# A change to a kernel

A Trainium2 kernel in Tile. Each change is traced through the code before it is run; then its result is given, and at the end why.

## The inputs

From the reference program:

~~~python
D_MODEL = 1024
BATCH = 1
SEQ = 512
DEPTH = 1
HEAD_DIM = 64
MIX_WIDTH = D_MODEL
FOX_WIDTH = MIX_WIDTH // 2
SB_WIDTH = MIX_WIDTH - FOX_WIDTH
N_FOX_HEADS = FOX_WIDTH // HEAD_DIM
N_SB_HEADS = SB_WIDTH // HEAD_DIM
IN_PROJ_WIDTH = 3 * FOX_WIDTH + 3 * SB_WIDTH + N_FOX_HEADS
Q_BLOCK = 128
N_MEM = 256
N_XATTN_HEADS = 4
XATTN_HEAD_DIM = D_MODEL // N_XATTN_HEADS
N_GROUPS = 4
EXPERTS_PER_GROUP = 4
N_EXPERTS = N_GROUPS * EXPERTS_PER_GROUP
TOP_K_IN_GROUP = 2
D_FF_EXPERT = D_MODEL // 4
EPS = 1e-6
kernel_name = "hymba_fox_stickbreak_hmoe_layer"
_drawn_inputs = setup_inputs
def setup_inputs(seed: int = 0) -> dict:
    key = jax.random.key(seed)
    ks = jax.random.split(key, 24)
    f32 = jnp.float32
    nrm = lambda k, shape, scale: jax.random.normal(k, shape, f32) * scale
    gain = lambda k, shape: 1.0 + 0.02 * jax.random.normal(k, shape, f32)
    L = DEPTH
    return {
        "x": jax.random.normal(ks[0], (BATCH, SEQ, D_MODEL), f32),
        "mem": jax.random.normal(ks[1], (BATCH, N_MEM, D_MODEL), f32),
        "norm_mix": gain(ks[2], (L, D_MODEL)),
        "w_in": nrm(ks[3], (L, D_MODEL, IN_PROJ_WIDTH), D_MODEL ** -0.5),
        "b_forget": 3.0 + 0.5 * jax.random.normal(ks[4], (L, N_FOX_HEADS), f32),
        "norm_fox_out": gain(ks[5], (L, FOX_WIDTH)),
        "norm_sb_out": gain(ks[6], (L, SB_WIDTH)),
        "w_out": nrm(ks[7], (L, MIX_WIDTH, D_MODEL), MIX_WIDTH ** -0.5),
        "norm_xattn": gain(ks[8], (L, D_MODEL)),
        "norm_mem": gain(ks[9], (L, D_MODEL)),
        "w_xq": nrm(ks[10], (L, D_MODEL, D_MODEL), D_MODEL ** -0.5),
        "w_xkv": nrm(ks[11], (L, D_MODEL, 2 * D_MODEL), D_MODEL ** -0.5),
        "w_xo": nrm(ks[12], (L, D_MODEL, D_MODEL), D_MODEL ** -0.5),
        "norm_ffn": gain(ks[13], (L, D_MODEL)),
        "w_router_group": nrm(ks[14], (L, D_MODEL, N_GROUPS), D_MODEL ** -0.5),
        "b_router_group": nrm(ks[15], (L, N_GROUPS), 0.01),
        "w_router_expert": nrm(ks[16], (L, D_MODEL, N_EXPERTS), D_MODEL ** -0.5),
        "b_router_expert": nrm(ks[17], (L, N_EXPERTS), 0.01),
        "w_exp_gate": nrm(ks[18], (L, N_EXPERTS, D_MODEL, D_FF_EXPERT), D_MODEL ** -0.5),
        "w_exp_up": nrm(ks[19], (L, N_EXPERTS, D_MODEL, D_FF_EXPERT), D_MODEL ** -0.5),
        "w_exp_down": nrm(ks[20], (L, N_EXPERTS, D_FF_EXPERT, D_MODEL), D_FF_EXPERT ** -0.5),
        "norm_final": gain(ks[21], (D_MODEL,)),
    }
def setup_inputs(seed=0):
    import zlib
    import numpy as np
    out = dict(_drawn_inputs(seed))
    spreads = {}
    factors = {'norm_fox_out': 3.122,
     'norm_sb_out': 3.081,
     'norm_xattn': 8.0,
     'norm_mem': 8.0,
     'norm_ffn': 2.87,
     'b_router_group': 64.0,
     'b_router_expert': 6.866,
     'norm_final': 7.56}
    for name, (base, spread) in spreads.items():
        noise = np.random.default_rng([zlib.crc32(name.encode()), seed]).standard_normal(out[name].shape)
        drawn = base * np.exp(spread * noise) if base else spread * noise
        out[name] = __import__('jax').numpy.asarray(drawn.astype(out[name].dtype))
    for name, factor in factors.items():
        out[name] = (out[name] * factor).astype(out[name].dtype)
    return out
~~~

## The kernel

This version passes the check below. Parts that the changes do not touch are left out, as marked.

~~~python
import itertools
from contextlib import ExitStack
import numpy as np
import concourse.bass as bass
import concourse.tile as tile
from concourse import mybir
from concourse.bass import ds
from concourse.masks import make_identity
F32 = mybir.dt.float32
F32R = mybir.dt.float32r
BF = mybir.dt.bfloat16
I32 = mybir.dt.int32
AF = mybir.ActivationFunctionType
OP = mybir.AluOpType
AX = mybir.AxisListType
PSUM = bass.MemoryType.PSUM
DRAM = bass.MemoryType.DRAM
S = 512
D = 1024
NT = 4
KT = 8
M = 256
HD = 64
NH = 8
XH = 4
NE = 16
FF = 256
CAP = 128
EPS = 1e-6
NEG = -1e30
LATE = NE - 2
def layer(ctx, tc, a, out, dbg=None):
# ... lines 33 to 41 left out
    def pool(c, name, bufs=1, space=None, side=None):
        kw = dict(name=name, bufs=bufs, reuse_waits="tile")
        if space is not None:
            kw["space"] = space
        if side is not None:
            kw["side"] = side
        return c.enter_context(tc.tile_pool(**kw))
# ... lines 49 to 53 left out
    W = {}
    def ring(**kinds):
        for kind, ps in kinds.items():
            W[kind] = itertools.cycle([(p, n) for p, n in ps for _ in range(n)])
    def wtile(kind, shape, dt):
        p, n = next(W[kind])
        return p.tile([128] + shape, dt, name=kind, bufs=n)
    def wload(src, shape):
        raw = wtile("w", shape, F32)
        o = 0
        for s in src:
            n = s.shape[-1]
            nc.sync.dma_start(raw[:, :, o:o + n], s)
            o += n
        return raw
    def wsplit(raw, shape):
        h = wtile("wh", shape, F32R)
        l = wtile("wl", shape, F32R)
        nc.scalar.copy(h, raw)
        nc.vector.tensor_sub(l, raw, h)
        return h, l
    def wget(src, shape):
        return wsplit(wload([src], shape), shape)
    def kmaj(w, cols):
        return w[:, cols].rearrange("(k p) c -> p k c", p=128)
    def rstd_of(ss, width):
        v = small.tile([128, 1], F32, name="rv")
        y = small.tile([128, 1], F32, name="ry")
        t = small.tile([128, 1], F32, name="rt")
        r = small.tile([128, 1], F32, name="rr")
        nc.scalar.activation(y, ss, AF.Ln, bias=eps, scale=1.0 / width)
        nc.scalar.activation(y, y, AF.Exp, scale=-0.5)
        nc.vector.tensor_scalar(v, ss, -0.5 / width, -0.5 * EPS, op0=OP.mult, op1=OP.add)
        nc.vector.scalar_tensor_tensor(t, y, y, v, op0=OP.mult, op1=OP.mult)
        nc.vector.scalar_tensor_tensor(r, t, 1.5, y, op0=OP.add, op1=OP.mult)
        return r
    def rms(wk, src, gain, dst, width):
        junk = wk.tile([128, D], BF, name="junk", bufs=1)
        ss = small.tile([128, 1], F32, name="ss")
        nc.scalar.activation(junk[:, :width], src, AF.Square, accum_out=ss)
        r = rstd_of(ss, width)
        nc.vector.scalar_tensor_tensor(dst, src, r, gain, op0=OP.mult, op1=OP.mult)
    def gain_bc(p, vec, width, bufs):
        g = p.tile([128, width], F32, name="gain", bufs=bufs)
        nc.gpsimd.dma_start(g, vec.partition_broadcast(128))
        return g
    def to_fm(ps, src, dh, dl, off, nk=8, k0=0):
        for half in range(nk // 4):
            pt = next(ps) if hasattr(ps, "__next__") else ps.tile([128, 4, 128], F32, name="tr")
            for j in range(4):
                k = half * 4 + j
                nc.tensor.transpose(pt[:, j, :], src[:, k * 128:(k + 1) * 128], ident)
            sl = (slice(None), slice(k0 + half * 4, k0 + half * 4 + 4), slice(off, off + 128))
            last = (nc.scalar.copy(dh[sl], pt), nc.vector.tensor_sub(dl[sl], pt, dh[sl]))
        return last
    def mm3(o, lhs, rhs, start, stop):
        (lh, ll), (rh, rl) = lhs, rhs
        nc.tensor.matmul(o, lh, rh, start=start, stop=False)
        nc.tensor.matmul(o, lh, rl, start=False, stop=False)
        nc.tensor.matmul(o, ll, rh, start=False, stop=stop)
    nc.scalar.preload_act_table_set("natural_log_exp_and_others")
    ident = consts.tile([128, 128], F32, name="ident")
    make_identity(nc, ident)
    eps = consts.tile([128, 1], F32, name="eps")
    nc.vector.memset(eps, EPS)
    identb = consts.tile([128, 128], BF, name="identb")
    nc.vector.tensor_copy(identb, ident)
    def affine(t, pattern, op, fill, base, cm):
        nc.gpsimd.affine_select(out=t, in_=t, pattern=pattern, compare_op=op,
                                fill=fill, base=base, channel_multiplier=cm)
    mark("ph1const")
    HO = hop.tile([128, NT, D], F32, name="HO")
# ... lines 126 to 130 left out
    negc = pc.tile([128, 128], BF, name="negc")
    nc.gpsimd.memset(negc, 0.0)
    affine(negc, [[1, 128]], OP.is_ge, NEG, 0, -1)
    negs = pc.tile([128, 128], BF, name="negs")
    nc.gpsimd.memset(negs, 0.0)
    affine(negs, [[1, 128]], OP.is_gt, NEG, 0, -1)
    tuneg = pc.tile([128, 512], F32, name="tuneg")
    nc.gpsimd.memset(tuneg, -1.0)
    affine(tuneg[:, 384:], [[-1, 128]], OP.is_ge, 0.0, 0, 1)
    one2 = pc.tile([2, S], F32, name="one2")
    nc.gpsimd.memset(one2, 1.0)
    vp = pool(c1, "vp", side="right")
    V = vp.tile([128, NT, D], F32, name="V")
    ps1 = ExitStack()
    pj = pool(ps1, "pj", bufs=2, space=PSUM)
    trp = pool(ps1, "trp", bufs=1, space=PSUM)
    zp = pool(ps1, "zp", bufs=1, space=PSUM)
    lgp = pool(ps1, "lgp", bufs=1, space=PSUM)
# ... lines 149 to 151 left out
    mh = mp.tile([128, KT, M], F32R, name="mh")
    ml = mp.tile([128, KT, M], F32R, name="ml")
    cu = ExitStack()
    up = pool(cu, "up", side="left")
    uh = up.tile([128, KT, S], F32R, name="uh")
    ul = up.tile([128, KT, S], F32R, name="ul")
    def three():
        while True:
            for p, n in ((trp, "tr"), (lgp, "lg"), (op_, "o4")):
                yield p.tile([128, 4, 128], F32, name=n)
    mark("norm")
    crow = pc.tile([64, S], F32R, name="crow")
    def forget(ff):
        fe = nw.tile([128, NT, 8], F32, name="fe", bufs=1)
# ... lines 166 to 168 left out
        lf = nw.tile([128, NT, 64], F32, name="lf", bufs=1)
# ... lines 170 to 172 left out
        cps = zp.tile([64, S], F32, name="Z", bufs=3)
# ... lines 174 to 176 left out
        ctmp = nw.tile([64, S], F32R, name="ctmp", bufs=1)
# ... lines 178 to 180 left out
    def v_load(g, c, only=None):
        lo = g * 1536 + 1024 + c * 256
        extra = g == 0 and c == 0
        raws = []
        for kh in (range(2) if only is None else (only,)):
            rows = w_in[kh * 512:(kh + 1) * 512, :].rearrange("(k p) c -> p k c", p=128)
            srcs = [rows[:, :, lo:lo + 256]] + ([rows[:, :, 3072:3080]] if extra else [])
            raws.append(wload(srcs, [4, 264 if extra else 256]))
        return raws
    def v_split(raws):
        return [wsplit(raw, list(raw.shape[1:])) for raw in raws]
    def v_tile(g, c, ws, t, ff=None):
        n = 264 if ff else 256
        tl = slice(t * 128, (t + 1) * 128)
        vps = pj.tile([128, n], F32, name="pj")
        for k in range(KT):
            h, l = ws[k // 4]
            mm3(vps, (uh[:, k, tl], ul[:, k, tl]), (h[:, k % 4, :], l[:, k % 4, :]),
                k == 0, k == KT - 1)
        nc.scalar.copy(V[:, t, g * 512 + c * 256:g * 512 + c * 256 + 256], vps[:, 0:256])
        if ff:
            nc.vector.tensor_add(ff[0][:, t, :], vps[:, 256:264], ff[1])
    def v_proj(g, c):
        extra = g == 0 and c == 0
        raws = v_load(g, c)
        with ExitStack() as after:
            for r in (done if extra else ()):
                after.enter_context(tc.issue_after(r.ins))
            ws = v_split(raws)
        if extra:
            bf = nw.tile([128, 8], F32, name="bf", bufs=1)
            nc.gpsimd.dma_start(bf, a["b_forget"][0].partition_broadcast(128))
            ff = nw.tile([128, NT, 8], F32, name="ff", bufs=1)
        for t in range(NT):
            v_tile(g, c, ws, t, (ff, bf) if extra else None)
        if extra:
            forget(ff)
    def qk_proj(g, p):
        res = []
        for which in range(2):
            lo = g * 1536 + which * 512 + p * 128
            h, l = wget(kmaj(w_in, slice(lo, lo + 128)), [KT, 128])
            ps = pj.tile([128, S], F32, name="pj")
            for k in range(KT):
                mm3(ps, (h[:, k, :], l[:, k, :]), (uh[:, k, :], ul[:, k, :]), k == 0, k == KT - 1)
            th = qk.tile([128, S], F32R, name="th", bufs=2)
            tl = qk.tile([128, S], F32R, name="tl", bufs=2)
            if which == 0:
                nc.scalar.activation(th, ps, AF.Copy, scale=0.125)
                nc.vector.scalar_tensor_tensor(tl, ps, 0.125, th, op0=OP.mult, op1=OP.subtract)
            else:
                nc.scalar.copy(th, ps)
                nc.vector.tensor_sub(tl, ps, th)
# ... lines 234 to 236 left out
        for hh in range(2):
            P = slice(hh * 64, hh * 64 + 64)
            QQ = qk.tile([128, S], F32R, name="QQ", bufs=6)
            KH = qk.tile([128, S], F32R, name="KH", bufs=6)
            parts = [(QQ, 0, qh[P, :]), (QQ, 64, ql[P, :]), (KH, 0, kh[P, :]), (KH, 64, kh[P, :])]
            if g:
                KL = qk.tile([128, S], F32R, name="KL", bufs=3)
                parts += [(KL, 0, kl[P, :]), (KL, 64, kl[P, :])]
                heads.append(((QQ, QQ), (KH, KL)))
            else:
                h = 2 * p + hh
                QX = qk.tile([66, S], F32R, name="QX", bufs=3)
                KX = qk.tile([66, S], F32R, name="KX", bufs=3)
# ... lines 250 to 252 left out
            for dst, o, src in parts:
                n = src.shape[0]
                src = src if src.dtype == F32 else src.bitcast(F32)
                nc.sync.dma_start(dst[o:o + n, :].bitcast(F32), src)
        return heads
    def av(o, i, pT, vcol):
        for s in range(i, NT):
            nc.tensor.matmul(o, pT[:, s - i, :], V[:, s, vcol:vcol + HD], start=s == i, stop=s == NT - 1)
    def transposed(p, w, copy):
        pt = trp.tile([128, NT, 128], F32, name="tr")
        for s in range(w // 128):
            nc.tensor.transpose(pt[:, s, :], p[:, s * 128:(s + 1) * 128], ident)
        pT = wk.tile([128, NT, 128], F32, name="pT", bufs=3)
        copy(pT[:, :w // 128, :], pt[:, :w // 128, :])
        return pT
    def fox_head(h, ops):
        Q, K = ops
        for i in range(NT):
# ... lines 271 to 273 left out
            lg = lgp.tile([128, S], F32, name="lg")
# ... lines 275 to 277 left out
            nm = small.tile([128, 1], F32, name="nm")
            nc.vector.reduce_max(nm, lg[:, :w], axis=AX.X, negate=True)
            p = wk.tile([128, S], F32, name="p", bufs=2)
            sm = small.tile([128, 1], F32, name="sm")
            nc.scalar.activation(p[:, :w], lg[:, :w], AF.Exp, bias=nm, scale=1.0, accum_out=sm)
            rs = small.tile([128, 1], F32, name="rs")
            nc.vector.reciprocal(rs, sm)
            pT = transposed(p, w, nc.vector.tensor_copy)
            o4 = op_.tile([128, HD], F32, name="o4")
            av(o4, i, pT, h * HD)
            nc.scalar.activation(HO[:, i, h * HD:(h + 1) * HD], o4, AF.Copy, scale=rs)
    def exp(o, src):
        nc.scalar.activation(o, src, AF.Exp)
    def sb_head(h, ops):
        Q, K = ops
        o4 = op_.tile([128, NT, HD], F32, name="o4")
        for blocks in ((0,), (1, 3), (2,)):
            z = zp.tile([128, 512], F32, name="Z", bufs=3)
# ... lines 296 to 305 left out
            e = wk.tile([128, 512], F32, name="sa", bufs=6)
# ... lines 307 to 310 left out
            c = wk.tile([128, 512], F32, name="sa", bufs=6)
# ... lines 312 to 325 left out
    g_mix = nw.tile([128, D], F32, name="gain", bufs=2)
# ... lines 327 to 332 left out
    for t in range(NT):
        if t:
            rms(nw, xts[t], g_mix, xts[t], D)
        else:
            junk = nw.tile([128, D], BF, name="junk", bufs=1)
            sh = small.tile([128, 2], F32, name="ssf")
            ss = small.tile([128, 1], F32, name="ss")
# ... lines 340 to 360 left out
    g_mem = nw.tile([128, D], F32, name="gain", bufs=2)
    nc.sync.dma_start(g_mem, a["norm_mem"][0].partition_broadcast(128))
    for t in range(2):
        xt = nw.tile([128, D], F32, name="mt", bufs=2)
# ... lines 365 to 389 left out
    kh_ = kmp.tile([128, KT, M], F32R, name="kmh")
    kl_ = kmp.tile([128, KT, M], F32R, name="kml")
    vm = kmp.tile([128, 2, D], F32, name="vm")
    for j2 in range(4):
        kps = pj.tile([128, 2, M], F32, name="pj")
# ... lines 395 to 403 left out
    def xv_weights(c):
        lo = D + c * 256
        return [wget(w_xkv[kh * 512:(kh + 1) * 512, lo:lo + 256].rearrange("(k p) c -> p k c", p=128), [4, 256])
                for kh in range(2)]
    def xv_proj(c, ws, ps, nm):
        vps = ps.tile([128, 2, 256], F32, name=nm)
        for t in range(2):
            tl = slice(t * 128, (t + 1) * 128)
            for k in range(KT):
                h, l = ws[k // 4]
                mm3(vps[:, t, :], (mh[:, k, tl], ml[:, k, tl]),
                    (h[:, k % 4, :], l[:, k % 4, :]), k == 0, k == KT - 1)
        nc.scalar.copy(vm[:, :, c * 256:(c + 1) * 256], vps)
# ... lines 417 to 422 left out
    pj = pool(ps2, "pj2", bufs=2, space=PSUM)
    trp = pool(ps2, "trp2", bufs=2, space=PSUM)
    lgp = pool(ps2, "lgp2", bufs=2, space=PSUM)
    wp2 = pool(cw, "wp2", side="right")
# ... lines 427 to 431 left out
    def fm_pair(p):
        return (p.tile([128, KT, S], F32R, name="fmh", bufs=1),
                p.tile([128, KT, S], F32R, name="fml", bufs=1))
    def token_major_proj(lhs, w, finish, then, ahead=None):
        lh, ll = lhs
        def unit(nh, kc):
            cs = slice(nh * 512, nh * 512 + 512)
            return wget(w[kc * 256:(kc + 1) * 256, cs].rearrange("(k p) c -> p k c", p=128), [2, 512])
        def mms(ps, t, kc, hl):
            h, l = hl
            tl = slice(t * 128, (t + 1) * 128)
            for kk in range(2):
                k = kc * 2 + kk
                mm3(ps, (lh[:, k, tl], ll[:, k, tl]), (h[:, kk, :], l[:, kk, :]), k == 0, k == KT - 1)
        pss = [pj.tile([128, 512], F32, name="pj" + "ab"[t % 2]) for t in range(NT)]
# ... lines 447 to 455 left out
        for t in range(NT):
            ps = pj.tile([128, 512], F32, name="pja")
# ... lines 458 to 463 left out
    g_mx = nw.tile([128, D], F32, name="gain", bufs=1)
    nc.gpsimd.dma_start(g_mx[:, 0:512], a["norm_fox_out"][0].partition_broadcast(128))
    nc.gpsimd.dma_start(g_mx[:, 512:1024], a["norm_sb_out"][0].partition_broadcast(128))
    for t in range(NT):
        u = fma.tile([128, D], F32, name="u", bufs=2)
        rms(nw, HO[:, t, 0:512], g_mx[:, 0:512], u[:, 0:512], 512)
        rms(nw, HO[:, t, 512:1024], g_mx[:, 512:1024], u[:, 512:1024], 512)
        to_fm(trp, u, mx[0], mx[1], t * 128)
    xv_proj(1, ws, lgp, "lg")
    def add_x(t, cs, ps):
        xr = fma.tile([128, 512], F32, name="xr", bufs=2)
        nc.sync.dma_start(xr, x2[t * 128:(t + 1) * 128, cs])
        nc.vector.tensor_add(HO[:, t, cs], ps, xr)
    ux = fm_pair(fmb)
    g_xa = gain_bc(nw, a["norm_xattn"][0], D, 1)
    def norm_xattn(t):
        u = fma.tile([128, D], F32, name="u", bufs=2)
        rms(nw, HO[:, t, :], g_xa, u, D)
        to_fm(trp, u, ux[0], ux[1], t * 128)
    mark("outproj")
    token_major_proj(mx, w_out, add_x, norm_xattn)
# ... lines 485 to 490 left out
    def look(h2, t):
        tl = slice(t * 128, (t + 1) * 128)
        lg = lgp.tile([128, 2, M], F32, name="lg")
# ... lines 494 to 498 left out
        nm = small.tile([128, 2], F32, name="nm2")
        nc.vector.reduce_max(nm, lg, axis=AX.X, negate=True)
        p = fma.tile([128, 2, M], F32, name="xp", bufs=2)
        sm = small.tile([128, 2], F32, name="sm2")
# ... lines 503 to 505 left out
        rs = small.tile([128, 2], F32, name="rs2")
# ... lines 507 to 509 left out
    def gathered(h2, t, p):
        tl = slice(t * 128, (t + 1) * 128)
        pt = trp.tile([128, 2, 2, 128], F32, name="tr")
# ... lines 513 to 515 left out
        pT = fma.tile([128, 2, 2, 128], F32, name="xpT", bufs=2)
        nc.vector.tensor_copy(pT, pt)
        ops = trp.tile([128, 4, 128], F32, name="tr")
# ... lines 519 to 529 left out
    for j in range(KT):
# ... lines 531 to 533 left out
        ps = pj.tile([128, S], F32, name="pj" + "ab"[j % 2])
# ... lines 535 to 549 left out
    NPRE = NEP + 3
    def esplit(raw, n):
        return wsplit(raw, [2, 512] if n % 6 < 4 else [1, D])
    def eslot(n, shape, dt):
        r = n % (NPRE + NEP2)
        p, bufs = (ep, NEP) if r < NEP else (wp, 3) if r < NPRE else (ep2[0], NEP2)
        return p.tile([128] + shape, dt, name="w", bufs=bufs)
    spare = iter(range(6 * NE, 12 * NE))
    def etile(shape, dt=F32):
        return eslot(next(spare), shape, dt)
    def eunit(n):
        e, u = divmod(n, 6)
        if u < 4:
# ... lines 563 to 565 left out
            shape = [2, 512]
        else:
            src = [a["w_exp_down"][0, e][(u - 4) * 128:(u - 3) * 128, :].unsqueeze(1)]
            shape = [1, D]
# ... lines 570 to 577 left out
    T = dram.tile([S, D], F32, name="T")
    Y = dram.tile([LATE * CAP + 1, D], F32, name="Y")
    G = dram.tile([S, NE], F32, name="G")
    zero8 = rt.tile([128, 8], F32, name="zero8")
    nc.gpsimd.memset(zero8, 0.0)
    nc.gpsimd.dma_start(Y[LATE * CAP:, :].rearrange("o (p c) -> (o p) c", p=128), zero8)
    grow = nw.tile([KT, 128], F32, name="gain", bufs=1)
    nc.gpsimd.dma_start(grow, a["norm_ffn"][0].rearrange("(k p) -> k p", p=128))
    gps = lgp.tile([128, KT], F32, name="lg")
    nc.tensor.transpose(gps, grow, ident[0:KT, 0:KT])
    gT = rp.tile([128, KT], F32, name="gT")
    nc.vector.tensor_copy(gT, gps)
    wr = rt.tile([128, KT, 20], F32, name="wr")
# ... lines 591 to 593 left out
    wra = rt.tile([128, KT, 64], F32R, name="wra")
    wrb = rt.tile([128, KT, 64], F32R, name="wrb")
# ... lines 596 to 601 left out
    both = rt.tile([64, 20], F32, name="both")
# ... lines 603 to 605 left out
    br = rt.tile([128, 20], F32, name="br")
    nc.gpsimd.dma_start(br[:, 0:4], a["b_router_group"][0].partition_broadcast(128))
    nc.gpsimd.dma_start(br[:, 4:20], a["b_router_expert"][0].partition_broadcast(128))
    R = rp.tile([128, NT, 20], F32, name="R")
    def rtile(shape, name, dt=F32):
        return rp.tile([128] + shape, dt, name=name)
    before = rt.tile([128, 4, 2, 4], F32, name="before")
# ... lines 613 to 615 left out
    picks = rt.tile([128, 5, 4], F32, name="picks")
# ... lines 617 to 621 left out
    iop = rp.tile([128, CAP], BF, name="iop")
    nc.gpsimd.iota(iop, pattern=[[1, CAP]], base=1, channel_multiplier=0,
                   allow_small_or_imprecise_dtypes=True)
    tokc = rp.tile([128, NT, 2], BF, name="tokc")
# ... lines 626 to 636 left out
    A = rtile([NT, NE], "A", BF)
    posm = rtile([NT, NE], "posm")
    rps = lgp.tile([64, NT, 128], F32, name="lg")
    def router_half(t, half):
        cs = slice(half * 512, half * 512 + 512)
        th = rt.tile([128, 4, 128], F32R, name="tfh", bufs=2)
        tl = rt.tile([128, 4, 128], F32R, name="tfl", bufs=2)
        to_fm(trp, HO[:, t, cs], th, tl, 0, nk=4)
        junk = nw.tile([128, D], BF, name="junk", bufs=1)
        nc.scalar.activation(junk[:, 0:512], HO[:, t, cs], AF.Square, accum_out=ss2[:, t, half:half + 1])
# ... lines 647 to 652 left out
    pps = lgp.tile([128, NT + 1, NE], F32, name="lg")
    pick = rt.tile([128, NT, CAP], F32, name="pick")
    def small_tile(w, name):
        return small.tile([128, w], F32, name=name)
    def route(t):
        rT = rt.tile([64, 128], F32, name="rT", bufs=2)
        W["rT"] = nc.scalar.copy(rT, rps[:, t, :])
        ss = small_tile(1, "ss")
        nc.vector.tensor_add(ss, ss2[:, t, 0:1], ss2[:, t, 1:2])
        r = rstd_of(ss, D)
        pt = trp.tile([128, 20], F32, name="tr")
        nc.tensor.matmul(pt, rT, both, start=True, stop=True)
        nc.vector.scalar_tensor_tensor(R[:, t, :], pt, r, br, op0=OP.mult, op1=OP.add)
        x = R[:, t, :].rearrange("p (s j) -> p s j", s=5)
        xi = x.unsqueeze(3).to_broadcast([128, 5, 4, 4])
        xj = x.unsqueeze(2).to_broadcast([128, 5, 4, 4])
        beat = rt.tile([128, 5, 4, 2, 4], F32, name="beat", bufs=2)
# ... lines 670 to 675 left out
        q = rt.tile([128, 5, 4], F32, name="q", bufs=2)
# ... lines 677 to 685 left out
        u = rt.tile([128, D], F32, name="un", bufs=1)
        nc.vector.scalar_tensor_tensor(u, HO[:, t, :], r, g_ff, op0=OP.mult, op1=OP.mult)
        nc.sync.dma_start(T[t * 128:(t + 1) * 128, :], u)
        W["pick"] = nc.vector.tensor_scalar(pick[:, t, :], iop, posm[:, t, 0:1], r, op0=OP.is_equal, op1=OP.mult)
    def picked(t):
        for k in range(KT):
            nc.tensor.matmul(xs[k // 4][:, k % 4, :], HO[:, t, k * 128:(k + 1) * 128], pick[:, t, :],
                             start=t == 0 and k % 4 == 0, stop=t == NT - 1, skip_group_check=True)
    def add_h(t, cs, ps):
        nc.vector.tensor_add(HO[:, t, cs], ps, HO[:, t, cs])
        router_half(t, cs.start // 512)
    pre = []
    def ahead():
        pre.extend(eunit(n) for n in range(NEP))
# ... lines 700 to 702 left out
    xs = [pj.tile([128, 4, 128], F32, name="pjb") for _ in range(2)]
# ... lines 704 to 708 left out
    cnt = rp.tile([128, NE], F32, name="cnt")
    nc.vector.tensor_copy(cnt, pps[:, NT, :])
    def token_lists(psp, nm, lo, hi):
        cols = range(lo, hi)
        ips = psp.tile([128, len(cols), 5], F32, name=nm)
        for n, c in enumerate(cols):
            oh = rp.tile([128, NT, CAP], BF, name="oh", bufs=2)
            for t in range(NT):
                nc.vector.tensor_scalar(oh[:, t, :], iop, posm[:, t, c:c + 1], None, op0=OP.is_equal)
                rhs = tokc[:, t, :] if c < LATE else tokw[:, t, c - LATE, :]
                nc.tensor.matmul(ips[:, n, 0:rhs.shape[-1]], oh[:, t, :], rhs, start=t == 0,
                                 stop=t == NT - 1)
        s = rp.tile([128, len(cols)], F32, name="lists", bufs=2)
        nc.vector.reduce_sum(s, ips[:, :, 0:2], axis=AX.X)
        done = nc.vector.tensor_copy(idx[:, lo:hi], s)
        if lo >= LATE:
            n = slice(lo - LATE, lo - LATE + 1)
            nc.vector.tensor_scalar(lidx[:, n], s, 1.0, None, op0=OP.add)
            nc.vector.reduce_sum(lw[:, n], ips[:, :, 2:5], axis=AX.X)
        return done
    tokw = rp.tile([128, NT, NE - LATE, 5], BF, name="tokw")
    lidx = rp.tile([128, NE - LATE], F32, name="lidx")
    lw = rp.tile([128, NE - LATE], F32, name="lw")
    idx = rp.tile([128, NE], I32, name="idx")
    cnti = rp.tile([128, NE + 1], I32, name="cnti")
    slots, places = [], []
    w1 = rp.tile([128, NT], F32, name="w1")
    w2 = rp.tile([128, NT], F32, name="w2")
    oh1 = rtile([NT, NE], "oh1")
    oh2 = rtile([NT, NE], "oh2")
    def gate_weights():
        gm = rtile([NT], "gm")
        nc.vector.reduce_max(gm, R[:, :, 0:4], axis=AX.X)
        nc.vector.scalar_tensor_tensor(oh1, rank[:, :, 1:5, :].rearrange("p t g e -> p t (g e)"), 0.0, A,
                                       op0=OP.is_equal, op1=OP.mult)
        ge = rtile([NT, 4], "ge")
        nc.vector.tensor_sub(ge, R[:, :, 0:4], gm.unsqueeze(2).to_broadcast([128, NT, 4]))
        nc.scalar.activation(ge, ge, AF.Exp)
        gs = rtile([NT], "gs")
        nc.vector.reduce_sum(gs, ge, axis=AX.X)
        gv = rtile([NT], "gv")
        nc.vector.reciprocal(gv, gs)
        nc.vector.tensor_sub(oh2, A, oh1)
        dm = rtile([NT], "dm")
        dl = rtile([NT, NE], "dl")
        nc.vector.tensor_sub(dl, oh2, oh1)
        nc.vector.tensor_mul(dl, dl, R[:, :, 4:20])
        nc.vector.reduce_sum(dm, dl, axis=AX.X)
        nc.scalar.activation(dm, dm, AF.Exp)
        dn = rtile([NT], "dn")
        nc.vector.tensor_scalar(dn, dm, 1.0, None, op0=OP.add)
        nc.vector.reciprocal(dn, dn)
        nc.vector.tensor_mul(w1, gv, dn)
        nc.vector.tensor_mul(w2, w1, dm)
        gate = [rtile([NT, NE], f"gate{n}") for n in range(2)]
        for x, oh, w in ((gate[0], oh1, w1), (gate[1], oh2, w2)):
            nc.vector.tensor_mul(x, oh, w.unsqueeze(2).to_broadcast([128, NT, NE]))
        nc.vector.tensor_add(gate[0], gate[0], gate[1])
        nc.sync.dma_start(G.rearrange("(t p) e -> p t e", p=128), gate[0])
        for n in range(NE - LATE):
            nc.vector.tensor_copy(tokw[:, :, n, 0:2], tokc)
        lt = gate[0][:, :, LATE:]
        for n in range(2, 5):
            nc.vector.tensor_copy(tokw[:, :, :, n], lt)
            if n < 4:
                nc.vector.tensor_sub(gate[1][:, :, LATE:], lt, tokw[:, :, :, n])
                lt = gate[1][:, :, LATE:]
    def slot_numbers():
        for n, oh in enumerate((oh1, oh2)):
            sl = rtile([NT, NE], "sl")
            pv = rtile([NT], f"pv{n}")
            ev = rtile([NT], f"ev{n}")
            nc.vector.tensor_mul(sl, posm, oh)
            nc.vector.reduce_sum(pv, sl, axis=AX.X)
            nc.vector.tensor_scalar(pv, pv, -1.0, None, op0=OP.add)
            nc.vector.tensor_mul(sl, oh, ebase.unsqueeze(1).to_broadcast([128, NT, NE]))
            nc.vector.reduce_sum(ev, sl, axis=AX.X)
            ok = rtile([NT], f"ok{n}")
            nc.vector.tensor_scalar(ok, pv, float(CAP), None, op0=OP.is_lt)
            nc.vector.scalar_tensor_tensor(ok, ev, float(LATE * CAP), ok, op0=OP.is_lt, op1=OP.mult)
            sf = rtile([NT], f"sf{n}")
            nc.vector.tensor_add(sf, pv, ev)
            nc.vector.scalar_tensor_tensor(sf, sf, float(-LATE * CAP), ok, op0=OP.add, op1=OP.mult)
            nc.vector.tensor_scalar(sf, sf, float(LATE * CAP), None, op0=OP.add)
            si = rp.tile([128, NT], I32, name=f"slot{n}")
            nc.vector.tensor_copy(si, sf)
            slots.append(si)
            places.append((pv, ev))
        cmax = rp.tile([128, 1], F32, name="cmax")
        nc.vector.reduce_max(cmax, cnt, axis=AX.X)
        nc.vector.tensor_copy(cnti[:, 0:NE], cnt)
        nc.vector.tensor_copy(cnti[:, NE:NE + 1], cmax)
    mark("lists")
    token_lists(lgp, "lg", 0, 1)
    c2.close()
    c3 = ExitStack()
    ep2[0] = pool(c3, "ep2", side="right")
    xp = pool(c3, "xp", side="right")
    def xtiles():
        return [xp.tile([128, KT, 128], F32R, name=n, bufs=2) for n in ("xh", "xl")]
    x = xtiles()
    xf = xp.tile([128, KT, 128], F32, name="y", bufs=2)
    for half in range(2):
        ks = slice(half * 4, half * 4 + 4)
        nc.vector.tensor_mul(xf[:, ks, :], xs[half], gT[:, ks].unsqueeze(2).to_broadcast([128, 4, 128]))
        nc.scalar.copy(x[0][:, ks, :], xf[:, ks, :])
        W["xl"] = nc.vector.tensor_sub(x[1][:, ks, :], xf[:, ks, :], x[0][:, ks, :])
    ps2.close()
    def overflow():
        Y2 = dram.tile([NE * 3 * CAP, D], F32, name="Y2")
        P2 = dram.tile([NE * 128, NT], F32, name="P2")
        wg = a["w_exp_gate"][0].rearrange("e d f -> (e d) f")
        wu = a["w_exp_up"][0].rearrange("e d f -> (e d) f")
        wd = a["w_exp_down"][0].rearrange("e f d -> (e f) d")
        most = nc.values_load(cnti[0:1, NE:NE + 1], min_val=0, max_val=S)
        with tc.If(most > CAP), ExitStack() as co:
            xo = pool(co, "xo", side="right")
            ps = pool(co, "ops", bufs=2, space=PSUM)
            zero = xo.tile([128, D], F32, name="zero")
            nc.vector.memset(zero, 0.0)
            oslots, ow = [], []
            for n, ((pv, ev), w) in enumerate(zip(places, (w1, w2))):
                wo = xo.tile([128, NT], F32, name=f"wo{n}")
                nc.vector.scalar_tensor_tensor(wo, pv, float(CAP), w, op0=OP.is_ge, op1=OP.mult)
                of = xo.tile([128, NT], F32, name=f"of{n}")
                nc.vector.tensor_scalar(of, pv, -float(CAP), 0.0, op0=OP.add, op1=OP.max)
                nc.vector.scalar_tensor_tensor(of, ev, 3.0, of, op0=OP.mult, op1=OP.add)
                oi = xo.tile([128, NT], I32, name=f"oslot{n}")
                nc.vector.tensor_copy(oi, of)
                oslots.append(oi)
                ow.append(wo)
            for e in range(NE):
                nc.sync.dma_start(P2[e * 128:(e + 1) * 128, :], posm[:, :, e])
            with tc.For_i(0, NE, 1) as e:
                pe = xo.tile([128, NT], F32, name="pe")
                nc.sync.dma_start(pe, P2[ds(e * 128, 128), :])
                for r in range(3):
                    n_e = nc.values_load(cnti[0:1, ds(e, 1)], min_val=0, max_val=S)
                    rows = Y2[ds(e * 3 * CAP + r * CAP, CAP), :]
                    with tc.If(n_e > CAP * (r + 1)) as more:
                        ior = xo.tile([128, CAP], F32, name="ior")
                        nc.vector.tensor_scalar(ior, iop, float(CAP * (r + 1)), None, op0=OP.add)
                        ips = ps.tile([128, 2], F32, name="ips", bufs=1)
                        for t in range(NT):
                            oh = xo.tile([128, CAP], BF, name="ooh", bufs=2)
                            nc.vector.tensor_scalar(oh, ior, pe[:, t:t + 1], None, op0=OP.is_equal)
                            nc.tensor.matmul(ips, oh, tokc[:, t, :], start=t == 0, stop=t == NT - 1)
                        sl = xo.tile([128, 1], F32, name="osl")
                        nc.vector.reduce_sum(sl, ips, axis=AX.X)
                        oidx = xo.tile([128, 1], I32, name="oidx")
                        nc.vector.tensor_copy(oidx, sl)
                        xe = xo.tile([128, D], F32, name="oxe")
                        nc.gpsimd.indirect_dma_start(
                            out=xe, out_offset=None, in_=T[:, :],
                            in_offset=bass.IndirectOffsetOnAxis(ap=oidx[:, :1], axis=0))
                        xT = xo.tile([128, KT, 128], F32, name="oxT")
                        for half in range(2):
                            pt = ps.tile([128, 4, 128], F32, name="opt")
                            for j in range(4):
                                k = half * 4 + j
                                nc.tensor.transpose(pt[:, j, :], xe[:, k * 128:(k + 1) * 128], ident)
                            nc.scalar.copy(xT[:, half * 4:half * 4 + 4, :], pt)
                        gu = ps.tile([128, 2 * FF], F32, name="ogu", bufs=1)
                        for c in range(4):
                            w = xo.tile([128, 2, 2 * FF], F32, name="ow", bufs=1)
                            for o, src in ((0, wg), (FF, wu)):
                                nc.sync.dma_start(w[:, :, o:o + FF],
                                                  src[ds(e * D + c * 256, 256), :].rearrange(
                                                      "(k p) f -> p k f", p=128))
                            for kk in range(2):
                                k = c * 2 + kk
                                nc.tensor.matmul(gu, xT[:, k, :], w[:, kk, :], start=k == 0,
                                                 stop=k == KT - 1)
                        sg = xo.tile([128, FF], F32, name="osg")
                        nc.scalar.activation(sg, gu[:, 0:FF], AF.Silu)
                        nc.vector.tensor_mul(sg, gu[:, FF:2 * FF], sg)
                        pt = ps.tile([128, 4, 128], F32, name="opt")
                        for f in range(2):
                            nc.tensor.transpose(pt[:, f, :], sg[:, f * 128:(f + 1) * 128], ident)
                        hT = xo.tile([128, 2, 128], F32, name="ohT")
                        nc.scalar.copy(hT, pt[:, 0:2, :])
                        wdt = xo.tile([128, 2, D], F32, name="owd")
                        nc.sync.dma_start(wdt, wd[ds(e * FF, FF), :].rearrange(
                            "(f p) d -> p f d", p=128))
                        y = xo.tile([128, D], F32, name="oy")
                        for nh in range(2):
                            cs = slice(nh * 512, nh * 512 + 512)
                            dp = ps.tile([128, 512], F32, name="odn")
                            for f in range(2):
                                nc.tensor.matmul(dp, hT[:, f, :], wdt[:, f, cs], start=f == 0,
                                                 stop=f == 1)
                            nc.scalar.copy(y[:, cs], dp)
                        nc.sync.dma_start(rows, y)
                    with more.Else():
                        nc.sync.dma_start(rows, zero)
            for t in range(NT):
                for n in range(2):
                    g = xo.tile([128, D], F32, name="oxe")
                    nc.gpsimd.indirect_dma_start(
                        out=g, out_offset=None, in_=Y2[:, :],
                        in_offset=bass.IndirectOffsetOnAxis(ap=oslots[n][:, t:t + 1], axis=0))
                    nc.vector.scalar_tensor_tensor(HO[:, t, :], g, ow[n][:, t:t + 1], HO[:, t, :],
                                                   op0=OP.mult, op1=OP.add)
            g_fin = gain_bc(xo, a["norm_final"], D, 1)
            for t in range(NT):
                ot = xo.tile([128, D], F32, name="oxe")
                rms(xo, HO[:, t, :], g_fin, ot, D)
                nc.sync.dma_start(out[t * 128:(t + 1) * 128, :], ot)
    xes = {}
    def gather(e):
        xe = xp.tile([128, D], F32, name="xe", bufs=3)
        nc.gpsimd.indirect_dma_start(out=xe, out_offset=None, in_=T[:, :],
                                     in_offset=bass.IndirectOffsetOnAxis(ap=idx[:, e:e + 1], axis=0))
        xes[e] = xe
    mark("experts")
    ps3 = ExitStack()
    gup = pool(ps3, "gup", bufs=2, space=PSUM)
    trp = pool(ps3, "trp3", bufs=2, space=PSUM)
    dnp = pool(ps3, "dnp", bufs=4, space=PSUM)
    raws, ylate = {}, []
    sws = {}
    def slot_weights(e):
        sw = xp.tile([128, NE], F32, name="sw", bufs=3)
        nc.gpsimd.indirect_dma_start(out=sw, out_offset=None, in_=G[:, :],
                                     in_offset=bass.IndirectOffsetOnAxis(ap=idx[:, e:e + 1], axis=0))
        sws[e] = sw[:, e:e + 1]
    def head(e):
        for n in range(6 * e, 6 * e + 6):
            raws[n] = pre[n] if n < NPRE else eunit(n)
        if e == 0:
            return
        x = xtiles()
        to_fm(trp, xes[e], *x, 0)
        if e + 2 < NE:
            gather(e + 2)
        if e < LATE - 1:
            slot_weights(e + 1)
        return x
    def gate_up(e, x):
        xh, xl = x
        gu = gup.tile([128, 2 * FF], F32, name="gu")
        for c in range(4):
            n = 6 * e + c
            with ExitStack() as after:
                for r in gates.get(n, ()):
                    after.enter_context(tc.issue_after(r.ins))
                h, l = esplit(raws[n], n)
            for kk in range(2):
                k = c * 2 + kk
                mm3(gu, (xh[:, k, :], xl[:, k, :]), (h[:, kk, :], l[:, kk, :]), k == 0, k == KT - 1)
        return gu
    head(0)
    gates = {n: (W["rT"], W["pick" if n < 1 else "xl"]) for n in range(4)}
    token_lists(trp, "tr", 1, 4)
    gather(1)
    gather(2)
    gate_weights()
    slot_weights(0)
    slot_weights(1)
    for e in range(NE):
        xn = head(e + 1) if e + 1 < NE else None
        gu = gate_up(e, x)
        x = xn
        if e + 4 < NE:
            token_lists(trp, "tr", e + 4, e + 5)
        if e == 2:
            slot_numbers()
        sg = xp.tile([128, FF], F32, name="sg", bufs=1)
        silu = nc.scalar.activation(sg, gu[:, 0:FF], AF.Silu)
        hid = xp.tile([128, FF], F32, name="hid", bufs=1)
        nc.vector.tensor_mul(hid, gu[:, FF:2 * FF], sg)
        pt = trp.tile([128, 4, 128], F32, name="tr")
        for f in range(2):
            nc.tensor.transpose(pt[:, f, :], hid[:, f * 128:(f + 1) * 128], ident)
        hh = xp.tile([128, 128], F32R, name="hh", bufs=2)
        hl = xp.tile([128, 128], F32R, name="hl", bufs=2)
        hf = xp.tile([128, 128], F32, name="hf", bufs=2)
        nc.scalar.copy(hh, pt[:, 0, :])
        nc.vector.tensor_copy(hf, pt[:, 1, :])
        nc.vector.tensor_sub(hl, pt[:, 0, :], hh)
        n = 6 * e + 4
        dh, dl = esplit(raws[n], n)
        late = e >= LATE
        if late:
            y = [etile([2, 512], F32R) for _ in range(2)]
            ylate.append(y)
        else:
            y = xp.tile([128, D], F32, name="y", bufs=2)
        for nh in range(2):
            cs = slice(nh * 512, nh * 512 + 512)
            dp = dnp.tile([128, 512], F32, name="dn")
            mm3(dp, (hh, hl), (dh[:, 0, cs], dl[:, 0, cs]), True, False)
            nc.tensor.matmul(dp, hf, raws[n + 1][:, 0, cs], start=False, stop=True)
            if late:
                w = lw[:, e - LATE:e - LATE + 1]
                nc.scalar.activation(y[0][:, nh, :], dp, AF.Copy, scale=w)
                nc.vector.scalar_tensor_tensor(y[1][:, nh, :], dp, w, y[0][:, nh, :],
                                               op0=OP.mult, op1=OP.subtract)
            else:
                nc.scalar.activation(y[:, cs], dp, AF.Copy, scale=sws[e])
        if not late:
            nc.sync.dma_start(Y[e * CAP:(e + 1) * CAP, :], y)
        if e == LATE:
            for n in range(2):
                for t in range(NT):
                    nc.gpsimd.indirect_dma_start(
                        out=HO[:, t, :], out_offset=None, in_=Y[:, :],
                        in_offset=bass.IndirectOffsetOnAxis(ap=slots[n][:, t:t + 1], axis=0),
                        compute_op=OP.add)
    with tc.issue_after(silu.ins):
        nc.scalar.preload_act_table_set("natural_log_exp_and_others")
    mark("combine")
    g_fin = etile([D])
    nc.gpsimd.dma_start(g_fin, a["norm_final"].partition_broadcast(128))
    P = etile([NE - LATE, NT, 128], F32R)
    for n in range(NE - LATE):
        for t in range(NT):
            nc.vector.tensor_scalar(P[:, n, t, :], iop, float(t * 128), lidx[:, n:n + 1],
                                    op0=OP.add, op1=OP.is_equal)
    junk = etile([2, 512], F32)
    for t in range(NT):
        ss = small.tile([128, 2], F32, name="ssf")
        for nh in range(2):
            cs = slice(nh * 512, nh * 512 + 512)
            cp = dnp.tile([128, 512], F32, name="dn")
            for n in range(NE - LATE):
                for part in range(2):
                    nc.tensor.matmul(cp, P[:, n, t, :], ylate[n][part][:, nh, :],
                                     start=n == 0 and part == 0, stop=n == 1 and part == 1)
            nc.vector.tensor_add(HO[:, t, cs], cp, HO[:, t, cs])
            nc.scalar.activation(junk[:, nh, :], HO[:, t, cs], AF.Square, accum_out=ss[:, nh:nh + 1])
        st = small.tile([128, 1], F32, name="ss")
        nc.vector.tensor_add(st, ss[:, 0:1], ss[:, 1:2])
        r = rstd_of(st, D)
        ot = etile([2, 512])
        for nh in range(2):
            cs = slice(nh * 512, nh * 512 + 512)
            nc.vector.scalar_tensor_tensor(ot[:, nh, :], HO[:, t, cs], r, g_fin[:, cs],
                                           op0=OP.mult, op1=OP.mult)
            nc.sync.dma_start(out[t * 128:(t + 1) * 128, cs], ot[:, nh, :])
    c3.close()
    cw.close()
    ps3.close()
    overflow()
_INS = ["x", "mem", "norm_mix", "w_in", "b_forget", "norm_fox_out", "norm_sb_out", "w_out",
        "norm_xattn", "norm_mem", "w_xq", "w_xkv", "w_xo", "norm_ffn", "w_router_group",
        "b_router_group", "w_router_expert", "b_router_expert", "w_exp_gate", "w_exp_up",
        "w_exp_down", "norm_final"]
def kernel(**inputs):
    import concourse.bacc as _bacc
    from concourse.bass_utils import run_bass_kernel_spmd as _run
    nc = _bacc.Bacc("TRN2", target_bir_lowering=False, num_devices=1)
    arrays, aps = {}, {}
    for name in _INS:
        arr = np.ascontiguousarray(inputs[name][:, ::-1] if name == "x" else inputs[name])
        arrays[f"in_{name}_dram"] = arr
        aps[name] = nc.dram_tensor(f"in_{name}_dram", arr.shape, mybir.dt.from_np(arr.dtype),
                                   kind="ExternalInput").ap()
    o = nc.dram_tensor("out_0_dram", (1, S, D), F32, kind="ExternalOutput").ap()
    with tile.TileContext(nc) as tc, ExitStack() as ctx:
        layer(ctx, tc, aps, o[0])
    r = _run(nc, [arrays], core_ids=[0])
    return np.ascontiguousarray(r.results[0]["out_0_dram"][:, ::-1])
~~~

## The check

Each version is built for the chip and then run in the instruction-level simulator with its race detector on. The run must end, and the outputs must be finite and agree with the reference within bounds. A version can fail by a data race, a semaphore race, a deadlock, NaN or inf, wrong values, a read of memory that it has not written, or a refusal by the build. The simulator fills memory that was never written with NaN and refuses most reads of bytes that still belong to an earlier tile. Tile gives a tile its slot at its first write; tiles of one tag take their slots in the order in which the code first writes them, while other ready work may be reordered; a deadlock over slots is found when the kernel is built. The race detector takes semaphore waits and drains, with what follows from them, as order. Queue order serves between TensorE's matmuls and transposes, except in the row-tile case below; on another engine it does not order a compute instruction's write after an earlier compute instruction's read, whatever the distance. It also counts as data races, when nothing orders them, two engines on one PSUM bank and 32-partition quadrant, reads included; two matmuls from different row tiles of one tiling mode into one bank and quadrant; and two Pool instructions in which different Q7 cores both read or both write the same 16 partitions, the cores being counted from each operand's start partition. A wait on an engine's compute instruction covers its earlier compute instructions. Most reads of SBUF or PSUM bytes last written under another tensor's name are refused, padding included.

## Change 1, to the kernel above

~~~diff
--- before.py
+++ after.py
@@ -958,17 +958,19 @@
                 mm3(gu, (xh[:, k, :], xl[:, k, :]), (h[:, kk, :], l[:, kk, :]), k == 0, k == KT - 1)
         return gu
     head(0)
-    gates = {n: (W["rT"], W["pick" if n < 1 else "xl"]) for n in range(4)}
-    token_lists(trp, "tr", 1, 4)
+    gates = {n: (W["rT"], W["pick" if n < 2 else "xl"]) for n in range(4)}
+    token_lists(trp, "tr", 1, 2)
     gather(1)
-    gather(2)
-    gate_weights()
-    slot_weights(0)
-    slot_weights(1)
     for e in range(NE):
         xn = head(e + 1) if e + 1 < NE else None
         gu = gate_up(e, x)
         x = xn
+        if e == 0:
+            token_lists(trp, "tr", 2, 4)
+            gather(2)
+            gate_weights()
+            slot_weights(0)
+            slot_weights(1)
         if e + 4 < NE:
             token_lists(trp, "tr", e + 4, e + 5)
         if e == 2:
~~~

### Trace

1. The hunks, in order.
 - `gates`: the choice `"pick" if n < 1` becomes `n < 2`, so unit 1 is queued behind `W["pick"]` instead of `W["xl"]`.
 - `token_lists(trp, "tr", 1, 4)` becomes `(1, 2)`. It touches `idx[:, 1:2]`, tags `oh` and `lists`, and one PSUM `tr` tile.
 - `gather(2)`, `gate_weights()`, `slot_weights(0)` and `slot_weights(1)` leave the code before the loop. They touch tags `xe` and `sw`, the DRAM tile `G`, `tokw`, `w1`, `w2`, `oh1` and `oh2`.
 - A block at `e == 0`, placed after `gate_up(0, x)`, now does `token_lists(trp, "tr", 2, 4)`, `gather(2)`, `gate_weights()`, `slot_weights(0)` and `slot_weights(1)`.

2. The gates. `W["rT"]` is `nc.scalar.copy(rT, ...)` and `W["pick"]` is a vector `tensor_scalar`. Both are set in `route`, which is partly left out, but these two lines are printed. `W["xl"]` is set in the `half` loop, before `gates` is built.
 Could unit 1 now be queued behind something that is issued later? Both anchors are emitted before `gate_up(0)`, so each edge points backwards. The split itself reads `raws[1]`, and Tile tracks that dependence whatever the anchor is. This edit changes scheduling only.

3. The early list. `token_lists(trp, "tr", 1, 2)` has `cols = range(1, 2)`, `ips` of [128, 1, 5] and `s` of [128, 1]. Its four matmuls run over t = 0..3 into `ips[:, 0, 0:2]`, with `start` at t = 0. The sum reads columns 0:2, and those are the ones written.
 The copy is `nc.vector.tensor_copy(idx[:, lo:hi], s)`, so it writes `idx[:, 1:2]`. Column 0 was written by `token_lists(lgp, "lg", 0, 1)`. When the loop begins, `idx` therefore holds columns 0 and 1, and columns 2 to 15 are unwritten. `gather(1)` reads `idx[:, 1:2]`, which has been written.

4. First trip, e = 0, in code order. The first line is `xn = head(e + 1) if e + 1 < NE else None`, which calls `head(1)`. The new block stands below `gate_up` and `x = xn`, so `head(1)` runs before it.
 - `raws[n]` is filled for n = 6..11. The inside of `eunit` is partly left out, and the diff does not touch it.
 - `to_fm(trp, xes[1], *x, 0)` finds `xes[1]` from `gather(1)`.
 - `if e + 2 < NE: gather(e + 2)` has 1 + 2 = 3 < 16, so it calls `gather(3)`.
 - `if e < LATE - 1: slot_weights(e + 1)` has 1 < 13, so it calls `slot_weights(2)`.

5. Who writes `idx[:, 3:4]` before `gather(3)`? The gather's offset is `bass.IndirectOffsetOnAxis(ap=idx[:, e:e + 1], axis=0)` with e = 3. In the old code `token_lists(trp, "tr", 1, 4)` had written columns 1, 2 and 3 before the loop.
 In the new code column 3 comes from `token_lists(trp, "tr", 2, 4)`, which is emitted later in the same trip. No other printed line writes `idx`: the only writer is `done = nc.vector.tensor_copy(idx[:, lo:hi], s)`, reached with ranges (0,1), (1,2), then (2,4) and one column at a time from 4.
 Could Tile move the writer ahead of the reader? Dependencies come from access history in code order. A read followed by a write of the same bytes is a write-after-read edge, so the write waits for the gather and cannot overtake it. The read meets unwritten bytes on every schedule.

6. What those bytes hold. `idx` is an `I32` tile in `rp`, with column 3 never written under that name. The bytes are either the simulator's NaN fill or an earlier tile's leftovers, and a read of either is refused. A NaN pattern taken as an int32 row number would also lie far outside the 512 rows of `T`.

7. `slot_weights(2)` in the same `head(1)`. It reads `idx[:, 2:3]`, unwritten for the reason in step 5. Its source is `in_=G[:, :]`, and the sole printed writer of `G` is `nc.sync.dma_start(G.rearrange(...), gate[0])` inside `gate_weights()`, now emitted after it. So it reads both an unwritten index column and a DRAM tile with no earlier write.
 Might the build object first to a tile read before its first write? What the builder does with an earlier read is not shown, so no verdict rests on that. It is a second instance of the same kind of fault.

8. The rings under the new order. Tag `xe` has `bufs=3`, and its first writes come as experts 1, 3, 2, then 4 from `head(2)`. Expert 1's readers are the transposes in `head(1)`, so a slot is free for expert 4. Expert 5 comes in `head(3)` after `to_fm` of `xes[3]`, and expert 6 in `head(4)` after expert 2's transposes.
 Tag `sw` has `bufs=3`, with order 2, 0, 1, then 3 in `head(2)` at e = 1. The tile for expert 0 has its last reader in the activation at e = 0. If slots instead rotate strictly, tile 3 waits for expert 2's activation, which needs `xes[2]` and not tile 3; `gather(4)` is already ahead of it. No cycle appears.

9. The remaining moved work. `gate_weights()` at e = 0 still precedes `slot_numbers()` at e = 2, which reads `oh1` and `oh2`. Outside `gate_weights()`, `tokw` is first read for c = 14, in `token_lists` at e = 10. `lw` and `lidx` come later still. `sws[0]` is set before the e = 0 activation that uses it as `scale`. In `token_lists(trp, "tr", 2, 4)`, `ips` is [128, 2, 5], 40 bytes per partition against a 2 KiB bank, and `s` is [128, 2], smaller than the former three columns. These consumers are in order.

10. A middle and the last trip. At e = 7, `head(8)` calls `gather(10)`. `token_lists` at e = 6 wrote column 10, and `slot_weights(9)` uses column 9 from e = 5. At e = 15 there is no head and no list. Only the first trip is broken: its `head(1)` needs columns 2 and 3 and the contents of `G`.

11. Weighing. The `gather(3)` read of `idx[:, 3:4]` is certain on every schedule and is emitted first. `slot_weights(2)` repeats the fault on `idx[:, 2:3]` and on `G`. A build refusal over the unwritten `G` is possible but unsupported by the printed lines. The forecast is a failure by a read of memory that was never written.

Verdict before the run: it reads memory that it has not written, or goes out of bounds (chance of passing: 2 in 100).

### Result

The version read memory that it had not written, or went out of bounds.

~~~text
RuntimeError: Attempt to read data for sbuf tensor idx_5201 (id: 835) accessed memory that's uninitialized
~~~

## Trying a fix

Steps 4, 5 and 7 found this fault: `idx_5201` is `idx`, whose columns 2 and 3 `head(1)` reads before their list; `G` is equally unwritten. A repair must defer `gather(3)` and `slot_weights(2)` into the new block, keeping the move and the expert loads' position.

~~~diff
--- before.py
+++ after.py
@@ -940,7 +940,7 @@
         x = xtiles()
         to_fm(trp, xes[e], *x, 0)
-        if e + 2 < NE:
+        if 1 < e < NE - 2:
             gather(e + 2)
-        if e < LATE - 1:
+        if 1 < e < LATE - 1:
             slot_weights(e + 1)
         return x
@@ -969,7 +969,9 @@
             token_lists(trp, "tr", 2, 4)
             gather(2)
+            gather(3)
             gate_weights()
             slot_weights(0)
             slot_weights(1)
+            slot_weights(2)
         if e + 4 < NE:
             token_lists(trp, "tr", e + 4, e + 5)
~~~

`head(1)` now only fills `raws` and transposes `xes[1]`. The block writes columns 2 and 3 and `G` before their gathers, and `head(2)` finds column 4. Tag `xe` runs 1, 2, 3, 4 and `sw` runs 0, 1, 2, 3, both with three slots and their first readers emitted before the fourth tile. The remaining risk is a slot or scheduling fault from work moved past `gate_up(0, x)`, in left-out lines; a pass is likely. Chance of passing: 88 in 100.

The patched version passed the check.

The run confirms that the patched version passes; it was not run on a chip. The patch cures the fault by emitting `gather(3)` and `slot_weights(2)` after their writers. It gives up their place ahead of `gate_up(0, x)`. The words "only fills `raws` and transposes" leave work out, since `to_fm` also copies and subtracts. The `gates` line was not tested alone.

## Why change 1 failed

The rule is that most reads of SBUF bytes with no earlier write in code order are refused, this gather's index read among them; it comes from the stated check. Tile orders a later write behind such a read and cannot supply it. Before the change, `token_lists(trp, "tr", 1, 4)` and `gate_weights()` stood ahead of the loop. By the code a chip would be harmed too: unwritten bytes would serve as row numbers, and neither call is repeated later.

The trace in hindsight. The forecast of a failing read was right. Step 5 decided it, by listing every range passed to `token_lists` and finding that column 3 is written only after `gather(3)`. Recounted: 1 + 2 = 3 for the gather, 6..11 for the units, 2 × 5 × 4 = 40 bytes for `ips`, column 10 written at e = 6 and column 9 at e = 5.

Step 7's doubt whether the build would object to `G` is settled: a program was built, and the simulator stopped it at `idx`. The second instance named there did not show in a run of its own. In the patched version `slot_weights(2)` follows both of its writers. Step 6's remark on the row number was not run.

To carry over. When setup before a loop is moved into the loop's first trip, list what each prefetch call in that trip reads (here `gather(e + 2)` and `slot_weights(e + 1)` inside `head(e + 1)`) and check that every index column and DRAM tile is written earlier in code order.
